# A change to a kernel

A Trainium2 kernel in raw Bass. Each change is traced through the code before it is run; then its result is given, and at the end why.

## The inputs

From the reference program:

~~~python
D_MODEL = 1024
BATCH = 1
SEQ = 4096
DEPTH = 1
DEC_BATCH = 8
DEC_SEQ = 16
PAST_LEN = 1024
CHUNK = 64
PLE_DIM = 256
H_A = 8
DK = 64
DV = 64
W_A = H_A * DV
QKV_A = 2 * H_A * DK + H_A * DV
CONV_W = 4
H_B = 8
D_B = 64
W_B = H_B * D_B
LEFT_CHUNKS = 8
BAND_PAST = LEFT_CHUNKS * CHUNK
MAX_REL = 128
N_REL = 2 * MAX_REL + 1
D_MIX = W_A + W_B
SPLIT_SIZES = (QKV_A, H_A, H_A, W_A, W_B, W_B, W_B, W_B)
D_PROJ = sum(SPLIT_SIZES)
EPS = 1e-6
kernel_name = 'hybrid_gdn_chunkband_streaming_step'
_drawn_inputs = setup_inputs
def setup_inputs(seed: int = 0) -> dict:
    key = jax.random.key(seed)
    ks = jax.random.split(key, 24)
    f32 = jnp.float32
    def nrm(k, shape, s):
        return jax.random.normal(k, shape, f32) * s
    wc = min(BAND_PAST, PAST_LEN)
    dt = jnp.exp(jax.random.uniform(ks[12], (DEPTH, H_A), f32, math.log(1e-3), math.log(1e-1)))
    return {
        'x_prompt': nrm(ks[0], (BATCH, SEQ, D_MODEL), 1.0),
        'x_sample': nrm(ks[1], (DEC_BATCH, DEC_SEQ, D_MODEL), 1.0),
        'state_conv': nrm(ks[2], (DEPTH, DEC_BATCH, CONV_W - 1, QKV_A), 1.0),
        'state_gdn': nrm(ks[3], (DEPTH, DEC_BATCH, H_A, DK, DV), 0.3),
        'cache_k': nrm(ks[4], (DEPTH, DEC_BATCH, wc, H_B, D_B), 1.0),
        'cache_v': nrm(ks[5], (DEPTH, DEC_BATCH, wc, H_B, D_B), 1.0),
        'p_prompt': nrm(ks[6], (DEPTH, BATCH, SEQ, PLE_DIM), 1.0),
        'p_sample': nrm(ks[7], (DEPTH, DEC_BATCH, DEC_SEQ, PLE_DIM), 1.0),
        'ln_g': 1.0 + nrm(ks[8], (DEPTH, D_MODEL), 0.05),
        'w_in': nrm(ks[9], (DEPTH, D_MODEL, D_PROJ), D_MODEL ** -0.5),
        'conv_w': nrm(ks[10], (DEPTH, CONV_W, QKV_A), CONV_W ** -0.5),
        'a_log': jnp.log(jax.random.uniform(ks[11], (DEPTH, H_A), f32, 1.0, 16.0)),
        'dt_bias': dt + jnp.log(-jnp.expm1(-dt)),
        'gdn_norm_g': 1.0 + nrm(ks[13], (DEPTH, DV), 0.05),
        'q_norm_g': 1.0 + nrm(ks[14], (DEPTH, D_B), 0.05),
        'k_norm_g': 1.0 + nrm(ks[15], (DEPTH, D_B), 0.05),
        'rel_bias': nrm(ks[16], (DEPTH, H_B, N_REL), 0.5),
        'w_out': nrm(ks[17], (DEPTH, D_MIX, D_MODEL), D_MIX ** -0.5),
        'w_ple_proj': nrm(ks[18], (DEPTH, PLE_DIM, D_MODEL), PLE_DIM ** -0.5),
        'ple_norm_g': 1.0 + nrm(ks[19], (DEPTH, D_MODEL), 0.05),
        'w_ple_gate': nrm(ks[20], (DEPTH, D_MODEL, D_MODEL), D_MODEL ** -0.5),
    }
def setup_inputs(seed=0):
    import zlib
    import numpy as np
    out = dict(_drawn_inputs(seed))
    spreads = {}
    factors = {'cache_k': 2.782,
     'gdn_norm_g': 3.034,
     'q_norm_g': 8.0,
     'rel_bias': 5.279,
     'ple_norm_g': 3.501}
    for name, (base, spread) in spreads.items():
        noise = np.random.default_rng([zlib.crc32(name.encode()), seed]).standard_normal(out[name].shape)
        drawn = base * np.exp(spread * noise) if base else spread * noise
        out[name] = jnp.asarray(drawn.astype(out[name].dtype))
    for name, factor in factors.items():
        out[name] = (out[name] * factor).astype(out[name].dtype)
    return out
~~~

## The kernel

This version passes the check below. Parts that the changes do not touch are left out, as marked.

~~~python
from contextlib import ExitStack
import concourse.bass as bass
import numpy as np
from concourse import mybir
F32 = mybir.dt.float32
F32R = mybir.dt.float32r
ACT = mybir.ActivationFunctionType
ALU = mybir.AluOpType
AX = mybir.AxisListType
P = 128
EPS = 1e-6
class Phase:
# ... lines 13 to 15 left out
    def sb(self, name, shape, dt=F32):
        return self.stack.enter_context(self.nc.sbuf_tensor(name, shape, dt))
    def ps(self, name, shape, dt=F32):
        return self.stack.enter_context(self.nc.psum_tensor(name, shape, dt))
    def sem(self, name):
        self.sems.append(self.nc.alloc_semaphore(name=name))
        return self.sems[-1]
# ... lines 23 to 28 left out
    for sem, value in regs:
# ... lines 30 to 56 left out
    D, KT, QKV = s.D, s.D // P, s.QKV
# ... lines 58 to 60 left out
    HA, N, HALO, TAPS = s.HA, 2 * P, s.CONVW - 1, s.CONVW
    C = s.DV
# ... lines 63 to 67 left out
    PAIRS = HA // 2
# ... lines 69 to 74 left out
        ph = Phase(nc, stack)
# ... lines 76 to 84 left out
        raw = [ph.sb(f"a_raw{i}", [P, HALO + N]) for i in range(RING)]
# ... lines 86 to 94 left out
        ident = ph.sb("a_ident", [P, P])
# ... lines 96 to 108 left out
        psB = ph.ps("a_psB", [P, 512])
        psG = [ph.ps(f"a_psG{i}", [P, 512]) for i in range(4)]
        psAB = ph.ps("a_psAB", [P, 512])
        psK = ph.ps("a_psK", [P, 512])
# ... lines 113 to 120 left out
        w_in = [ph.sem(f"a_w_in{i}") for i in range(SLOTS)]
# ... lines 122 to 152 left out
        stored = [ph.sem(f"a_stored{i}") for i in range(2)]
# ... lines 154 to 668 left out
    C = 64
    HALF = C // 2
# ... lines 671 to 674 left out
    v, g, e, sp = [], [], [], []
# ... lines 676 to 738 left out
    when, at, left = {}, {k: 0 for k in lists}, {k: 0.0 for k in lists}
# ... lines 740 to 756 left out
def project_b(nc, d, s):
    D, KT = s.D, s.D // P
    TILES = s.SEQ // P + 1
    W = s.HB * s.DB
    ZA, Q, K, V, ZB = range(5)
    FIRST = s.QKV + 2 * s.HA
    H, DB = s.HB, s.DB
    C, HA = s.DV, s.HA
# ... lines 765 to 767 left out
    LOADS = (Q, K, V, ZA, ZB)
# ... lines 769 to 794 left out
    with ExitStack() as stack:
        ph = Phase(nc, stack)
# ... lines 797 to 802 left out
        ROWS = 3
        rows = [ph.sb(f"b_rows{i}", [P, W]) for i in range(ROWS)]
# ... lines 805 to 811 left out
        M = [ph.sb(f"b_M{i}", [P, C, C]) for i in range(3)]
        E = ph.sb("b_E", [P, C, C])
# ... lines 814 to 818 left out
        rk, krow, ketr = (ph.sb(f"b_{k}", [P, C]) for k in ("rk", "krow", "ketr"))
# ... lines 820 to 829 left out
        w_in = [ph.sem(f"b_w_in{i}") for i in range(STAGES)]
# ... lines 831 to 843 left out
        stored = [ph.sem(f"b_stored{i}") for i in range(ROWS)]
# ... lines 845 to 874 left out
        def staged(seg, k):
            m = KT * (LOADS.index(seg) - 2) + k
            if m < 0:
                there = M[2 if seg == Q else 1][:, 8 * k:8 * (k + 1), :].rearrange("p a b -> p (a b)")
# ... lines 879 to 882 left out
        def recurrence(eng, counter, tmp, n, j, first, last, made, col=None):
            N, U = matrices(n)
# ... lines 885 to 914 left out
        def _(sp):
# ... lines 916 to 919 left out
            def load_w(seg, k):
                m = KT * (LOADS.index(seg) - 2) + k
                if m >= STAGES:
# ... lines 923 to 929 stand in the diff
                    sp.wait_ge(gained, gains.index(u) + 1)
# ... lines 931 to 935 left out
                sp.dma_start(d.rows_b[t * P:(t + 1) * P, seg * W:(seg + 1) * W], rows[u % ROWS][:, :])\
                    .then_inc(stored[u % ROWS], 16)
# ... lines 938 to 1014 left out
        def _(pool):
# ... lines 1016 to 1020 left out
            def solve(u):
                for step in plan["g"].get(u, ()):
                    kind, n, x = (step + (0, 0))[:3]
                    N, U = matrices(n)
# ... lines 1025 to 1159 left out
        def _(v):
# ... lines 1161 to 1169 left out
            def solve(u):
                for step in plan["v"].get(u, ()):
                    kind, n, x = (step + (0, 0))[:3]
                    N, U = matrices(n)
# ... lines 1174 to 1262 left out
def delta_masks(stream):
# ... lines 1264 to 1266 left out
    ok = j <= i
    tables = [np.where(ok, 0, -BIG), np.where(ok & (i // stream == j // stream), 0, -BIG), np.eye(P), -level(1)]
    tables += [level(b) for b in LEVELS]
    tables += [(j // stream == i) | (i - P // stream == j // stream % 2)]
    return np.ascontiguousarray(np.stack(tables, 1).astype(np.float32))
def delta(nc, d, s):
    NT = s.SEQ // P
    NCH = 2 * NT
# ... lines 1275 to 1283 stand in the diff
            return [ph.sb(f"d_{name}{i}", shape) for i in range(n)]
        ident = ph.sb("d_ident", [P, P])
        gain = ph.sb("d_gain", [P, C])
        exponent = ph.sb("d_exponent", [P, H])
# ... lines 1288 to 1321 stand in the diff
        g_gt = ph.sem("d_g_gt")
        conv_in = [ph.sem(f"d_conv_in{i}") for i in range(3)]
        c_in = [ph.sem(f"d_c_in{i}") for i in range(BUFS)]
# ... lines 1325 to 1331 stand in the diff
        s_vt = ph.sem("d_s_vt")
        g_qd = ph.sem("d_g_qd")
# ... lines 1334 to 1337 left out
        s_vn = ph.sem("d_s_vn")
        t_ds = ph.sem("d_t_ds")
        v_state = ph.sem("d_v_state")
        s_sgt = ph.sem("d_s_sgt")
        t_o = ph.sem("d_t_o")
        s_o = ph.sem("d_s_o")
        s_osq = ph.sem("d_s_osq")
        v_oss = ph.sem("d_v_oss")
        v_floor = ph.sem("d_v_floor")
        g_var = ph.sem("d_g_var")
        g_orn = ph.sem("d_g_orn")
        g_zg = ph.sem("d_g_zg")
        g_o1 = ph.sem("d_g_o1")
# ... lines 1351 to 1362 stand in the diff
        block = stack.enter_context(nc.Block())
        @block.sync
        def _(sp):
            sp.dma_start(gain[:, :], d.gdn_g.partition_broadcast(P)).then_inc(consts, 16)
            sp.dma_start(gt_all[:, :, :], d.gt.partition_broadcast(P)).then_inc(consts, 16)
# ... lines 1368 to 1374 stand in the diff
            def load(t):
                b, z = t % BUFS, t % ZBUFS
                if t >= BUFS:
                    sp.wait_ge(t_o, 2 * 2 * (t - BUFS + 1))
                    sp.wait_ge(g_qd, t - BUFS + 1)
                ok = c_in[b]
                for e in range(2):
# ... lines 1382 to 1400 stand in the diff
                load(t)
            for t in range(NT):
                if t >= 2:
                    store(t - 2)
                if t % 2 == 1 and t // 2 + 3 < NT // 2:
# ... lines 1406 to 1408 left out
            store(NT - 2)
            store(NT - 1)
            sp.wait_ge(v_state, 2 + 2 * NCH)
            last = S[NCH % 2]
            for e in range(2):
                sp.dma_start(d.gdn_p.rearrange("(a e) k v -> e k a v", e=2)[e], last[e * C:(e + 1) * C, :, :])\
# ... lines 1415 to 1421 stand in the diff
            g.memset(exponent[:, :], -0.5).then_inc(filled, 1)
            g.wait_ge(filled, 3)
            g.wait_ge(consts, 32)
            for e in range(2):
                half = slice(e * C, (e + 1) * C)
                g.tensor_copy(gt[half, :, :], gt_all[half, :, e * PAIRS:(e + 1) * PAIRS]).then_inc(g_gt, 1)
                g.wait_ge(g_gt, e + 1)
            def scaled(t):
                b = t % BUFS
                loaded(g, t)
                if t >= 2:
                    g.wait_ge(t_qs, 2 * 2 * (t - 1))
                g.tensor_tensor(Qd[t % 2][:, :, :].rearrange("p a (c i) -> p c a i", c=2),
# ... lines 1435 to 1456 stand in the diff
            for t in range(NT):
                gate(t)
                if t + 1 < NT:
# ... lines 1460 to 1462 left out
            out_norm(NT - 1)
# ... lines 1464 to 1492 stand in the diff
                    e.wait_ge(v_state, 2 * n + x + 1)
                    for p in (2 * x, 2 * x + 1):
                        e.activation(sgt[:, p, :], old[:, p, :], ACT.Copy, scale=gt[:, slot(n), p:p + 1]).then_inc(s_sgt, 1)
            e.wait_ge(g_gt, 2)
            values(0)
            for n in range(NCH):
# ... lines 1499 to 1505 left out
                if n % 2 == 1 and t + 1 < NT:
                    values(t + 1)
            out_rows(NCH - 1)
            out_square(NT - 1)
# ... lines 1510 to 1593 stand in the diff
        def _(v):
# ... lines 1595 to 1621 stand in the diff
                for x in range(2):
                    two = slice(2 * x, 2 * x + 2)
                    v.wait_ge(t_ds, 2 * n + x + 1)
# ... lines 1625 to 1654 stand in the diff
def delta_sample(nc, d, s, cache):
    H, C = s.HA, s.DV
    PAIRS, GH = H // 2, H // 2
    W = H * C
    NS, TS = s.DECB, s.DECT
    NL = LEVELS.index(TS)
    G, TAPS, HALO = s.QKV // P, s.CONVW, s.CONVW - 1
    R = NS * HALO
    BANK = 512
    RQ = 2 * TS
# ... lines 1665 to 1685 left out
    with ExitStack() as stack:
        ph = Phase(nc, stack)
        masks = ph.sb("e_masks", [P, M_OWN + 1, P])
        ident = ph.sb("e_ident", [P, P])
# ... lines 1690 to 1703 left out
        za = ph.sb("e_za", [P, W])
# ... lines 1705 to 1708 left out
        eg, bg, td, et, oss, ovar, orn = (ph.sb(f"e_{k}", [P, H]) for k in ("eg", "bg", "td", "et", "oss", "ovar", "orn"))
        gt = ph.sb("e_gt", [P, H, NS])
        qn, kn, kb, vb, r1, r, vg, o = (ph.sb(f"e_{k}", [P, W]) for k in ("qn", "kn", "kb", "vb", "r1", "r", "vg", "o"))
        vn, out, osq = r1, qn, sq[:, 0, :]
        KT = ph.sb("e_KT", [P, PAIRS, P])
# ... lines 1714 to 1719 left out
        S = ph.sb("e_S", [P, PAIRS, NS, P])
        sgt = ph.sb("e_sgt", [P, PAIRS * NS, C])
        S_new = work[:, :].rearrange("p (a b c) -> p a b c", a=PAIRS, b=NS)
        vg2 = DT[:, :, :].rearrange("p h n -> p (h n)").rearrange("p (x w) -> p x w", x=2)
        ps = [ph.ps(f"e_ps{i}", [P, BANK]) for i in range(8)]
        raw_in = ph.sem("e_raw_in")
        last_in = ph.sem("e_last_in")
        loaded = ph.sem("e_loaded")
# ... lines 1728 to 1731 left out
        s_ok = ph.sem("e_s_ok")
# ... lines 1733 to 1739 stand in the diff
            eng.wait_ge(t_ok, after(T_STEPS, name))
# ... lines 1741 to 1746 left out
        def heads(x):
            return x.rearrange("p (h c) -> p h c", h=H)
        def pairs(x):
# ... lines 1750 to 1757 left out
        def _(sp):
# ... lines 1759 to 1766 left out
            with nc.allow_non_contiguous_dma(reason="a row of decays and betas per token, once"):
                sp.dma_start(gb[:, 0:H], d.gcT[:, at].rearrange("h t -> t h")).then_inc(loaded, 16)
                sp.dma_start(gb[:, H:], d.betaT[:, at].rearrange("h t -> t h")).then_inc(loaded, 16)
                for b in range(NS):
                    end = s.SEQ + (b + 1) * TS - 1
                    sp.dma_start(g_end[b * TS:(b + 1) * TS, :], d.gcT[:, end].partition_broadcast(TS)).then_inc(loaded, 16)
# ... lines 1773 to 1779 stand in the diff
                    sp.dma_start(S[e * C:(e + 1) * C, p, :, e * C:(e + 1) * C],
# ... lines 1781 to 1783 left out
            sp.dma_start(d.rel_ext, ext[:, :]).then_inc(stored, 16)
            for_s(sp, "out p 2")
            sp.dma_start(d.conv_s, out_s[:, :]).then_inc(stored, 16)
            sp.dma_start(d.conv_p, out_p[:, :]).then_inc(stored, 16)
            for_v(sp, f"S {QUADS - 1}")
            for p in range(PAIRS):
# ... lines 1790 to 1797 stand in the diff
            g.memset(exponent[:, :], -0.5).then_inc(g_ok, 1)
            g.memset(S[:, :, :, :], 0.0).then_inc(g_ok, 1)
# ... lines 1800 to 1802 left out
            g.tensor_scalar(var[:, 0:H], ssq[:, 0:H], float(C), float(C) * EPS, ALU.mult, ALU.add).then_inc(g_ok, 1)
            g.tensor_scalar(var[:, H:], ssq[:, H:], 1.0, EPS, ALU.mult, ALU.add).then_inc(g_ok, 1)
# ... lines 1805 to 1815 left out
            g.tensor_scalar(ovar[:, :], oss[:, :], 1.0 / C, EPS, ALU.mult, ALU.add).then_inc(g_ok, 1)
# ... lines 1817 to 1819 left out
        def _(pe):
# ... lines 1821 to 1826 left out
            def per_head(bank, g, left, rhs):
                for j in range(GH):
                    h = g * GH + j
                    last = nc.tensor.matmul(ps[bank][:, j * P:(j + 1) * P], left(h), rhs(h), start=True, stop=True)
                last.then_inc(t_ok, 1)
# ... lines 1832 to 1836 left out
            for g in range(G):
                cols = slice(g % 4 * P, (g % 4 + 1) * P)
# ... lines 1839 to 2064 left out
    NT = s.SEQ // P
    H, C = s.HB, s.DB
    PAIRS, W = H // 2, H * C
# ... lines 2068 to 2074 left out
        ph = Phase(nc, stack)
# ... lines 2076 to 2092 left out
        ident = ph.sb("f_ident", [P, P])
# ... lines 2094 to 2098 left out
        psO = ph.ps("f_psO", [P, PAIRS * P])
# ... lines 2100 to 2119 left out
        stored = [ph.sem(f"f_stored{i}") for i in range(2)]
# ... lines 2121 to 2126 left out
        def keys(a):
            back = min(a.t, BACK)
            return a.t - back, back + 1
# ... lines 2130 to 2391 left out
    BUFS = 3
    def __init__(self, nc, stack, s):
        W, KT = s.HB * s.DB, s.BAND // P
        def sb(name, shape):
            return stack.enter_context(nc.sbuf_tensor(name, shape, F32))
        self.rows = sb("g_rows", [P, 2 * W])
# ... lines 2398 to 2400 left out
        self.rows_in, self.zb_in = nc.alloc_semaphore(name="g_rows_in"), nc.alloc_semaphore(name="g_zb_in")
# ... lines 2402 to 2411 left out
        W, C, TS = s.HB * s.DB, s.DB, s.DECT
# ... lines 2413 to 2421 left out
    NS, TS = s.DECB, s.DECT
    H, C = s.HB, s.DB
    PAIRS, W = H // 2, H * C
# ... lines 2425 to 2429 left out
    BUFS = cache.BUFS
    HALF = KEYS // 2
    assert H * TS == P
    with ExitStack() as stack:
        ph = Phase(nc, stack)
        ph.sems += cache.sems
        rows, zb, k, v_ = cache.rows, cache.zb, cache.k, cache.v
# ... lines 2437 to 2448 left out
        heads = ph.sb("g_heads", [P, H])
        own, own_inv = ph.sb("g_own", [P, 2]), ph.sb("g_own_inv", [P, 2])
        part, both = ph.sb("g_part", [P, C]), ph.sb("g_both", [P, C])
        ident, anti = ph.sb("g_ident", [P, P]), ph.sb("g_anti", [P, P])
# ... lines 2453 to 2455 left out
        psO = ph.ps("g_psO", [P, 512])
# ... lines 2457 to 2459 left out
        rows_in, zb_in, k_in, v_in = cache.rows_in, cache.zb_in, cache.k_in, cache.v_in
# ... lines 2461 to 2465 left out
        stored = ph.sem("g_stored")
# ... lines 2467 to 2511 left out
            def turned(b):
                e.wait_ge(turn_ps, b + 1)
                if b:
                    e.wait_ge(o_ps, b)
                e.activation(probT[:, :, :], turn[:, 0:KT * P].rearrange("p (k n) -> p k n", k=KT), ACT.Copy)\
                    .then_inc(probT_ok, 1)
# ... lines 2518 to 2537 left out
            def keys(b):
                pe.wait_ge(k_in[b % BUFS], 16 * (b // BUFS + 1))
                for p in range(PAIRS):
                    done = PAIRS // 2 * b + p // 2
                    if done:
                        pe.wait_ge((kT_even, kT_odd)[p % 2], done)
                    for j in range(KT):
                        last = nc.tensor.transpose(ps_k[p % 2][:, j * P:(j + 1) * P], k[b % BUFS][:, j, p * P:(p + 1) * P],
                                                   ident[:, :])
                    last.then_inc(kT_ps, 1)
# ... lines 2548 to 2657 left out
def combine(nc, d, s):
    D, MIX = s.D, 2 * s.HB * s.DB
    PT = s.PLE // P
    PAIRS = s.SEQ // (2 * P)
    BANK = 512
    KQ = D // 2 // P
# ... lines 2664 to 2673 left out
    SUMS = {"b": ((3, 3), (5, 5)), "a": ((5, 2), (4, 4))}
# ... lines 2675 to 2695 left out
    at = {x: n for n, x in enumerate(units)}
# ... lines 2697 to 2702 left out
        before = [n for n in uses[i] if units[n][0] < r]
        return max(before) + 1 if before else 0
    def places(x):
        return ((SUM_TO[x], ALU.add),) if x in SUMS else PUT[x]
# ... lines 2707 to 2716 left out
    with ExitStack() as stack:
        ph = Phase(nc, stack)
# ... lines 2719 to 2729 left out
        rows = [ph.sb(f"h_rows{i}", [P, 2, D]) for i in range(2)]
# ... lines 2731 to 2735 left out
        ident = ph.sb("h_ident", [P, P])
# ... lines 2737 to 2741 left out
        raw = [raw_11[:, :, :], rows[1][:, :, :].rearrange("p a (b c) -> p (a b) c", c=BANK), raw_21[:, :, :], spare[:, :, :]]
# ... lines 2743 to 2750 left out
        q_in = [ph.sem(f"h_q_in{q}") for q in range(4)]
# ... lines 2752 to 2756 left out
        rows_in = [ph.sem(f"h_rows_in{i}") for i in range(2)]
# ... lines 2758 to 2762 left out
        turned, prod = ph.sem("h_turned"), ph.sem("h_prod")
# ... lines 2764 to 2773 left out
        def tokens(r):
            first = (r - S1 - 1 if gated(r) else r) * 2 * P
            return first, 1 if sample(r) else 2
# ... lines 2777 to 2783 left out
        def _(sp):
            def load_rows(r):
# ... lines 2786 to 2789 left out
                sp.dma_start(rows[b][:, 0:n, :], by_tile(d.h if gated(r) else d.mixed, r)).then_inc(rows_in[b], 16)
            def load_x(r):
                if r >= 2:
                    sp.wait_ge(h_out[r % 2], 16 * (r // 2))
# ... lines 2794 to 2812 stand in the diff
            load_rows(1)
            for r in range(S1 + 1):
                if r + 2 <= S1 + 1:
                    sp.wait_ge(turned, r + 2)
# ... lines 2817 to 2836 left out
            for r in range(S1 + 1, S2 + 1):
# ... lines 2838 to 2841 left out
                for a in ((1, 0) if n == 2 else (0,)):
                    sp.wait_ge(y_ok, max(done_at[r, 2 * a], done_at[r, 2 * a + 1]))
                    first = tokens(r)[0] + a * P
                    there = d.y_s if sample(r) else d.y_p[first:first + P, :]
# ... lines 2846 to 3218 left out
def build(nc, args, outs, s, masks, columns):
    d = Dram()
    (x_prompt, x_sample, state_conv, state_gdn, cache_k, cache_v, p_prompt, p_sample, ln_g, w_in, conv_w, a_log,
     dt_bias, gdn_norm_g, q_norm_g, k_norm_g, rel_bias, w_out, w_ple_proj, ple_norm_g, w_ple_gate) = args
# ... lines 3223 to 3228 stand in the diff
    d.gdn_g, d.q_g, d.k_g, d.rel = gdn_norm_g[0], q_norm_g[0], k_norm_g[0], rel_bias[0]
    d.w_out, d.w_ple, d.ple_g, d.w_gate = w_out[0], w_ple_proj[0], ple_norm_g[0], w_ple_gate[0]
# ... lines 3231 to 3236 left out
    def scratch(name, shape):
        return nc.dram_tensor(name, shape, F32, kind="Internal").ap()
# ... lines 3239 to 3241 left out
    NCH, NT = s.SEQ // s.DV, s.SEQ // P
    d.qkvB = scratch("qkvB", [NT // 2, P, s.QKV // P, 2 * P])
    d.kq = scratch("kq", [NCH, s.HA, 2, s.DV, s.DV])
    d.UQ = scratch("UQ", [2, s.DV, NT, s.HA, 2, s.DV])
    d.gcC, d.betaC, d.ketr = (scratch(k, [NCH, s.HA, s.DV]) for k in ("gcC", "betaC", "ketr"))
    d.krow, d.qrow = (scratch(k, [NCH, s.HA, s.DV]) for k in ("krow", "qrow"))
    d.gt = scratch("gt", [NCH, s.HA])
    d.ssqT = scratch("ssqT", [s.HA, s.SEQ])
    d.lastT = scratch("lastT", [s.QKV, s.CONVW - 1])
    d.rawT_s = scratch("rawT_s", [s.QKV, P])
    d.mixed = scratch("mixed", [T, 2 * s.HB * s.DB])
# ... lines 3253 to 3257 left out
    d.rows_b = scratch("rows_b", [T, 5 * s.HB * s.DB])
# ... lines 3259 to 3267 left out
def columns_first(rows):
    T, N = rows.shape
    tiles = np.reshape(rows, (T // P, P, N // P, P))
# ... lines 3271 to 3276 stand in the diff
    out["pT_s"] = columns_first(np.reshape(inputs["p_sample"][0], (s.DECB * s.DECT, s.PLE)))
    return out
def sizes(inputs):
    s = Sizes()
    _, s.SEQ, s.D = inputs["x_prompt"].shape
    s.DECB, s.DECT, _ = inputs["x_sample"].shape
    _, s.CONVW, s.QKV = inputs["conv_w"].shape
    s.HA = inputs["a_log"].shape[1]
# ... lines 3285 to 3287 left out
    s.DV = inputs["gdn_norm_g"].shape[1]
# ... lines 3289 to 3292 left out
def kernel(**inputs):
# ... lines 3294 to 3297 left out
    outputs = [(1, s.SEQ, s.D), (s.DECB, s.DECT, s.D), (1, 1, s.CONVW - 1, s.QKV), (1, 1, s.HA, s.DV, s.DV),
# ... lines 3299 to 3306 left out
    columns = {name: nc.dram_tensor(f"in_{name}", a.shape, F32, kind="ExternalInput").ap() for name, a in laid.items()}
# ... lines 3308 to 3311 left out
~~~

## The check

Each version is built for the chip and then run in the instruction-level simulator with its race detector on. The run must end, and the outputs must be finite and agree with the reference within bounds. A version can fail by a data race, a semaphore race, a deadlock, NaN or inf, wrong values, a read of memory that it has not written, or a refusal by the build. The simulator fills memory that was never written with NaN and refuses most reads of bytes that still belong to an earlier tile. The race detector takes semaphore waits and drains, with what follows from them, as order. Queue order serves between TensorE's matmuls and transposes, except in the row-tile case below; on another engine it does not order a compute instruction's write after an earlier compute instruction's read, whatever the distance. It also counts as data races, when nothing orders them, two engines on one PSUM bank and 32-partition quadrant, reads included; two matmuls from different row tiles of one tiling mode into one bank and quadrant; and two Pool instructions in which different Q7 cores both read or both write the same 16 partitions, the cores being counted from each operand's start partition. A wait on an engine's compute instruction covers its earlier compute instructions. Most reads of SBUF or PSUM bytes last written under another tensor's name are refused, padding included.

## Change 1, to the kernel above

~~~diff
--- before.py
+++ after.py
@@ -923,7 +923,8 @@
                     sp.wait_ge(w_lo_ok, 2 * KT + m - STAGES + 1)
                 there, ok, count = staged(seg, k)
                 at = FIRST + seg * W
-                sp.dma_start(there, d.w_in[k * P:(k + 1) * P, at:at + W]).then_inc(ok, 16)
+                src = d.w_za[k * P:(k + 1) * P, :] if seg == ZA else d.w_in[k * P:(k + 1) * P, at:at + W]
+                sp.dma_start(there, src).then_inc(ok, 16)
             def store(u):
                 n, seg = units[u]
                 if u in gains:
@@ -1275,9 +1276,9 @@
     H, C = s.HA, s.DV
     PAIRS = H // 2
     W = H * C
-    HW = W // 2
+    HALF = W // 2
     BUFS, ZBUFS = 6, 8
-    LOADS = 3
+    LOADS = 4
     with ExitStack() as stack:
         ph = Phase(nc, stack)
         def some(name, shape, n=BUFS):
@@ -1288,34 +1289,32 @@
         gt_all = ph.sb("d_gt_all", [P, NCH, H])
         gt = ph.sb("d_gt", [P, NCH, PAIRS])
         conv_T = some("conv_T", [P, 3 * PAIRS, 2 * P], 3)
-        UQ = some("UQ", [P, H, 2, C])
+        UQ = some("UQ", [P, 2, PAIRS, 2, C])
         sc = some("sc", [P, 2, PAIRS, C])
-        rows = ph.sb("d_rows", [3 * H, s.SEQ])
+        rows = ph.sb("d_rows", [3 * PAIRS, NCH, 2, C])
         za = some("za", [P, W], ZBUFS)
         Qd = some("Qd", [P, PAIRS, P], 2)
-        kt = some("kt", [P, W], 2)
-        vt = some("vt", [P, W], 2)
-        scal = ph.sb("d_scal", [P, NT, 3 * H])
-        key_gain = ph.sb("d_key_gain", [P, NT, H])
+        kt = some("kt", [P, 2, PAIRS, C], 2)
+        vt = some("vt", [P, 2, PAIRS, C], 2)
+        scal = ph.sb("d_scal", [P, NCH, 3 * PAIRS])
+        key_gain = ph.sb("d_key_gain", [P, NCH, PAIRS])
         S = some("S", [P, PAIRS, C], 2)
         sgt = ph.sb("d_sgt", [P, PAIRS, C])
-        r = ph.sb("d_r", [P, W])
-        vn = ph.sb("d_vn", [P, W])
-        o = some("o_rows", [P, W], 2)
+        r = some("r", [P, PAIRS, C], 2)
+        vn = some("vn", [P, PAIRS, C], 2)
+        o = some("o_rows", [P, 2, PAIRS, C], 2)
         osq = ph.sb("d_osq", [P, W])
         oss = ph.sb("d_oss", [P, H])
-        floor = ph.sb("d_floor", [P, NT, H])
+        floor = ph.sb("d_floor", [P, NCH, PAIRS])
         ovar = ph.sb("d_ovar", [P, H])
         orn = ph.sb("d_orn", [P, H])
         o1 = ph.sb("d_o1", [P, W])
         out = some("out", [P, W], 2)
         psA = ph.ps("d_psA", [P, W])
         psB = ph.ps("d_psB", [P, W])
-        psC = [ph.ps(f"d_psC{i}", [P, 2, W]) for i in range(2)]
-        psS = [x[:, :, 0:2 * C].rearrange("p e (a c) -> p e a c", a=2) for x in psC]
-        psV = [x[:, 0, 2 * C:6 * C] for x in psC]
-        psD = [x[:, 1, 2 * C:4 * C].rearrange("p (a c) -> p a c", a=2) for x in psC]
-        psO = ph.ps("d_psO", [P, 2, W])[:, :, 0:PAIRS * C].rearrange("p e (a c) -> p e a c", a=PAIRS)
+        psC = [ph.ps(f"d_psC{i}", [P, W]) for i in range(2)]
+        psS, psV, psD = ([x[:, m * 2 * C:(m + 1) * 2 * C].rearrange("p (a c) -> p a c", a=2) for x in psC] for m in range(3))
+        psO = [ph.ps(f"d_psO{i}", [P, W])[:, 0:HALF].rearrange("p (a c) -> p a c", a=PAIRS) for i in range(2)]
         consts = ph.sem("d_consts")
         filled = ph.sem("d_filled")
         cleared = ph.sem("d_cleared")
@@ -1325,7 +1324,8 @@
         za_in = [ph.sem(f"d_za_in{i}") for i in range(ZBUFS)]
         rows_in = ph.sem("d_rows_in")
         t_rows = ph.sem("d_t_rows")
-        t_prep = ph.sem("d_t_prep")
+        t_vp = ph.sem("d_t_vp")
+        t_kp = ph.sem("d_t_kp")
         v_scal = ph.sem("d_v_scal")
         v_key = ph.sem("d_v_key")
         v_kt = ph.sem("d_v_kt")
@@ -1351,12 +1351,13 @@
         g_out = ph.sem("d_g_out")
         stored = [ph.sem(f"d_stored{i}") for i in range(2)]
         state_out = ph.sem("d_state_out")
-        def heads(x):
-            return x.rearrange("p (a e c) -> p e a c", a=PAIRS, e=2)
-        def per_head(x):
-            return x.rearrange("p (e a) -> p e a", e=2).unsqueeze(3).to_broadcast([P, 2, PAIRS, C])
+        def flat(x):
+            return x[:, :, :, :].rearrange("p c a i -> p (c a i)")
+        def by_head(x):
+            return x.rearrange("p (h i) -> p h i", i=C)
         def raw(t):
             return conv_T[t // 2 % 3][:, :, t % 2 * P:(t % 2 + 1) * P]
+        EVEN_ODD = [slice(e * C, (e + 1) * C) for e in range(2)]
         def loaded(eng, t):
             eng.wait_ge(conv_in[t // 2 % 3], 16 * (t // 6 + 1))
             eng.wait_ge(c_in[t % BUFS], 16 * LOADS * (t // BUFS + 1))
@@ -1368,7 +1369,8 @@
             qrow = d.qrow.rearrange("(a e n) h i -> a e n h i", e=2, n=16)
             def load_raw(x):
                 if x >= 3:
-                    sp.wait_ge(t_prep, 2 * (x - 2))
+                    sp.wait_ge(t_vp, 4 * (x - 2))
+                    sp.wait_ge(t_kp, 4 * (x - 2))
                     sp.wait_ge(g_qd, 2 * (x - 2))
                     sp.wait_ge(t_sk, 2 * 2 * 2 * (x - 2))
                 sp.dma_start(conv_T[x % 3][:, :, :], d.qkvB[x]).then_inc(conv_in[x % 3], 16)
@@ -1382,19 +1384,30 @@
                     half = slice(e * C, (e + 1) * C)
                     sp.dma_start(sc[b][half, :, :, :],
                                  qrow[t // 16, :, t % 16, e * PAIRS:(e + 1) * PAIRS].partition_broadcast(C)).then_inc(ok, 16)
-                sp.dma_start(UQ[b][:, :, :, :], d.UQ[:, :, t].rearrange("e j h x i -> (e j) h x i")).then_inc(ok, 16)
+                for e in range(2):
+                    sp.dma_start(UQ[b][e * C:(e + 1) * C, :, :, :, :].rearrange("j c a x i -> j c (a x i)"),
+                                 d.UQ[:, :, t, e * PAIRS:(e + 1) * PAIRS].rearrange("c j a x i -> j c (a x i)")).then_inc(ok, 16)
                 if t >= ZBUFS:
                     sp.wait_ge(g_out, t - ZBUFS + 1)
-                sp.dma_start(za[z][:, :], d.rows_b[t * P:(t + 1) * P, 0:W]).then_inc(za_in[z], 16)
+                for e in range(2):
+                    there = za[z][e * C:(e + 1) * C, :].rearrange("i (c w) -> i c w", c=2)
+                    sp.dma_start(there, tokens(d.rows_b, t, e)).then_inc(za_in[z], 16)
+            def tokens(x, t, e):
+                return x[t * P:(t + 1) * P, e * HALF:(e + 1) * HALF].rearrange("(c i) w -> i c w", c=2)
             def store(t):
                 sp.wait_ge(g_out, t + 1)
-                sp.dma_start(d.mixed[t * P:(t + 1) * P, 0:W], out[t % 2][:, :]).then_inc(stored[t % 2], 16)
+                for e in range(2):
+                    here = out[t % 2][e * C:(e + 1) * C, :].rearrange("i (c w) -> i c w", c=2)
+                    sp.dma_start(tokens(d.mixed, t, e), here).then_inc(stored[t % 2], 16)
             for n in range(NCH // 16):
-                for first, src in ((0, d.ketr), (2 * H, d.krow)):
-                    there = rows[first:first + H, n // 2 * 32 * C:(n // 2 + 1) * 32 * C]
-                    sp.dma_start(there.rearrange("h (c e i) -> h c e i", e=2, i=C)[:, :, n % 2, :],
-                                 src[16 * n:16 * (n + 1)].rearrange("c h i -> h c i")).then_inc(rows_in, 16)
-            sp.dma_start(rows[H:2 * H, :], d.ssqT).then_inc(rows_in, 16)
+                for first, src in ((0, d.ketr), (2 * PAIRS, d.krow)):
+                    there = rows[first:first + PAIRS, n // 2 * 32:(n // 2 + 1) * 32].rearrange("a (c x) e i -> a c x e i", x=2)
+                    for e in range(2):
+                        sp.dma_start(there[:, :, n % 2, e, :], src[16 * n:16 * (n + 1), e * PAIRS:(e + 1) * PAIRS]
+                                     .rearrange("c a i -> a c i")).then_inc(rows_in, 16)
+            for e in range(2):
+                sp.dma_start(rows[PAIRS:2 * PAIRS, :, e, :], d.ssqT[e * PAIRS:(e + 1) * PAIRS, :]
+                             .rearrange("a (n i) -> a n i", i=C)).then_inc(rows_in, 16)
             for t in range(BUFS):
                 if t % 2 == 0:
                     load_raw(t // 2)
@@ -1415,7 +1428,7 @@
                     .then_inc(state_out, 16)
             sp.wait_ge(state_out, 32)
             for b in range(2):
-                sp.wait_ge(stored[b], 16 * (NT // 2))
+                sp.wait_ge(stored[b], 32 * (NT // 2))
         @block.gpsimd
         def _(g):
             identity(g, ident, filled)
@@ -1435,22 +1448,23 @@
                                 raw(t)[:, 0:PAIRS, :].rearrange("p a (c i) -> p c a i", c=2),
                                 sc[b][:, :, :, :], ALU.mult).then_inc(g_qd, 1)
             def gate(t):
-                z = za[t % ZBUFS][:, :].rearrange("p (h c) -> p h c", h=H)
-                g.wait_ge(za_in[t % ZBUFS], 16 * (t // ZBUFS + 1))
+                z = by_head(za[t % ZBUFS][:, :])
+                g.wait_ge(za_in[t % ZBUFS], 32 * (t // ZBUFS + 1))
                 g.tensor_tensor(z, z, gain[:, :].unsqueeze(1).to_broadcast([P, H, C]), ALU.mult).then_inc(g_zg, 1)
             def out_norm(t):
                 g.wait_ge(v_oss, t + 1)
-                g.tensor_tensor(ovar[:, :], oss[:, :], floor[:, t, :], ALU.add).then_inc(g_var, 1)
+                g.tensor_tensor(ovar[:, :], oss[:, :], floor[:, 2 * t:2 * t + 2, :].rearrange("p c a -> p (c a)"), ALU.add).then_inc(g_var, 1)
                 g.wait_ge(g_var, t + 1)
                 g.tensor_tensor(orn[:, :], ovar[:, :], exponent[:, :], ALU.pow).then_inc(g_orn, 1)
                 g.wait_ge(g_orn, t + 1)
                 if t:
                     g.wait_ge(g_out, t)
-                g.tensor_tensor(heads(o1[:, :]), heads(o[t % 2][:, :]), per_head(orn[:, :]), ALU.mult).then_inc(g_o1, 1)
+                g.tensor_tensor(by_head(o1[:, :]), by_head(flat(o[t % 2])), orn[:, :].unsqueeze(2).to_broadcast([P, H, C]), ALU.mult)\
+                    .then_inc(g_o1, 1)
                 g.wait_ge(g_o1, t + 1)
                 g.wait_ge(g_zg, t + 1)
                 if t >= 2:
-                    g.wait_ge(stored[t % 2], 16 * (t // 2))
+                    g.wait_ge(stored[t % 2], 32 * (t // 2))
                 g.tensor_tensor(out[t % 2][:, :], o1[:, :], za[t % ZBUFS][:, :], ALU.mult).then_inc(g_out, 1)
             scaled(0)
             g.wait_ge(v_floor, 1)
@@ -1464,29 +1478,27 @@
         @block.scalar
         def _(e):
             def values(t):
-                e.wait_ge(t_prep, t + 1)
+                e.wait_ge(t_vp, 2 * (t + 1))
                 if t >= 2:
                     e.wait_ge(v_r, 2 * 2 * (t - 1))
-                e.activation(vt[t % 2][:, :], psB[:, :], ACT.Copy).then_inc(s_vt, 1)
+                e.activation(flat(vt[t % 2]), psB[:, :], ACT.Copy).then_inc(s_vt, 1)
             def new_values(n):
-                c = slice(n % 2 * C, (n % 2 + 1) * C)
                 for x in range(2):
-                    at = slice(x * HW, (x + 1) * HW)
                     e.wait_ge(t_tr, 2 * n + x + 1)
                     if n >= 2:
                         e.wait_ge(t_o, 2 * (n - 2) + x + 1)
-                    e.activation(vn[c, at], psV[x][c, :], ACT.Copy).then_inc(s_vn, 1)
+                    e.activation(vn[n % 2][:, 2 * x:2 * x + 2, :], psV[x], ACT.Copy).then_inc(s_vn, 1)
             def out_rows(n):
-                t, c = n // 2, slice(n % 2 * C, (n % 2 + 1) * C)
+                t = n // 2
                 e.wait_ge(t_o, 2 * (n + 1))
                 if n % 2 == 0 and t >= 2:
                     e.wait_ge(g_o1, t - 1)
-                e.activation(heads(o[t % 2][c, :]), psO[c, :, :, :], ACT.Copy).then_inc(s_o, 1)
+                e.activation(o[t % 2][:, n % 2, :, :], psO[n % 2], ACT.Copy).then_inc(s_o, 1)
             def out_square(t):
                 e.wait_ge(s_o, 2 * (t + 1))
                 if t:
                     e.wait_ge(v_oss, t)
-                e.activation(osq[:, :], o[t % 2][:, :], ACT.Square, scale=float(C) ** -0.5).then_inc(s_osq, 1)
+                e.activation(osq[:, :], flat(o[t % 2]), ACT.Square, scale=float(C) ** -0.5).then_inc(s_osq, 1)
             def decayed(n):
                 old = S[n % 2]
                 for x in range(2):
@@ -1510,84 +1522,93 @@
         @block.tensor
         def _(pe):
             pe.wait_ge(filled, 2)
-            def prepare(t):
-                b = t % BUFS
+            def turned(out, t, first, c):
+                for p in range(PAIRS):
+                    for rows_e in EVEN_ODD:
+                        last = nc.tensor.matmul(out[rows_e, (c * PAIRS + p) * C:(c * PAIRS + p + 1) * C],
+                                                raw(t)[rows_e, first + p, c * C:(c + 1) * C], ident[rows_e, rows_e], start=True, stop=True)
+                return last
+            def turn_values(t, c):
                 loaded(pe, t)
                 if t:
-                    pe.wait_ge(v_kt, t)
                     pe.wait_ge(s_vt, t)
-                for p in range(PAIRS):
-                    nc.tensor.transpose(psA[:, p * P:(p + 1) * P], raw(t)[:, PAIRS + p, :], ident[:, :])
-                for p in range(PAIRS):
-                    last = nc.tensor.transpose(psB[:, p * P:(p + 1) * P], raw(t)[:, 2 * PAIRS + p, :], ident[:, :])
-                last.then_inc(t_prep, 1)
+                turned(psB, t, 2 * PAIRS, c).then_inc(t_vp, 1)
+            def turn_keys(t, c):
+                if t:
+                    pe.wait_ge(v_kt, 2 * (t - 1) + c + 1)
+                turned(psA, t, PAIRS, c).then_inc(t_kp, 1)
             def places(n):
                 c = n % 2
-                return n // 2, slice(c * C, (c + 1) * C), S[n % 2]
+                return n // 2, c, slice(c * C, (c + 1) * C), S[n % 2]
             def half_heads(x):
-                return [(p, e, 2 * p + e, slice((2 * p + e) * C, (2 * p + e + 1) * C), slice(e * C, (e + 1) * C))
-                        for p in (2 * x, 2 * x + 1) for e in range(2)]
+                return [(p, p - 2 * x, rows_e) for p in (2 * x, 2 * x + 1) for rows_e in EVEN_ODD]
             def keys_state(n, x):
-                t, c, old = places(n)
+                t, c, cols, old = places(n)
                 pe.wait_ge(v_state, 2 * n + x + 1)
-                for p, e, h, at, rows_e in half_heads(x):
-                    last = nc.tensor.matmul(psS[x][c, e, p - 2 * x, :], raw(t)[rows_e, PAIRS + p, c], old[rows_e, p, :],
+                for p, a, rows_e in half_heads(x):
+                    last = nc.tensor.matmul(psS[x][rows_e, a, :], raw(t)[rows_e, PAIRS + p, cols], old[rows_e, p, :],
                                             start=True, stop=True)
                 last.then_inc(t_sk, 1)
             def queries_state(n, x):
-                t, c, old = places(n)
+                t, c, cols, old = places(n)
                 if x == 0:
                     pe.wait_ge(g_qd, t + 1)
                     if n >= 2:
                         pe.wait_ge(s_o, n - 1)
-                for p, e, h, at, rows_e in half_heads(x):
-                    last = nc.tensor.matmul(psO[c, e, p, :], Qd[t % 2][rows_e, p, c], old[rows_e, p, :], start=p == 0, stop=False)
+                for p, a, rows_e in half_heads(x):
+                    last = nc.tensor.matmul(psO[c][rows_e, p, :], Qd[t % 2][rows_e, p, cols], old[rows_e, p, :], start=p == 0, stop=False)
                 last.then_inc(t_qs, 1)
             def solved(n, x):
-                t, c, old = places(n)
+                t, c, cols, old = places(n)
                 pe.wait_ge(v_r, 2 * n + x + 1)
-                for p, e, h, at, rows_e in half_heads(x):
-                    to = slice((h - 4 * x) * C, (h - 4 * x + 1) * C)
-                    last = nc.tensor.matmul(psV[x][c, to], UQ[t % BUFS][c, e * PAIRS + p, 0, :], r[c, at], start=True, stop=True)
+                for p, a, rows_e in half_heads(x):
+                    last = nc.tensor.matmul(psV[x][rows_e, a, :], UQ[t % BUFS][rows_e, c, p, 0, :], r[c][rows_e, p, :], start=True, stop=True)
                 last.then_inc(t_tr, 1)
             def outputs(n, x):
-                t, c, old = places(n)
+                t, c, cols, old = places(n)
                 pe.wait_ge(s_vn, 2 * n + x + 1)
                 pe.wait_ge(t_qs, 2 * n + 2)
-                for p, e, h, at, rows_e in half_heads(x):
-                    last = nc.tensor.matmul(psO[c, e, p, :], UQ[t % BUFS][c, e * PAIRS + p, 1, :], vn[c, at], start=False, stop=p == PAIRS - 1)
+                for p, a, rows_e in half_heads(x):
+                    last = nc.tensor.matmul(psO[c][rows_e, p, :], UQ[t % BUFS][rows_e, c, p, 1, :], vn[c][rows_e, p, :],
+                                            start=False, stop=p == PAIRS - 1)
                 last.then_inc(t_o, 1)
             def new_state(n, x):
-                t, c, old = places(n)
+                t, c, cols, old = places(n)
                 pe.wait_ge(s_vn, 2 * n + x + 1)
-                if x == 0 and n % 2 == 0:
-                    pe.wait_ge(v_kt, t + 1)
-                for p, e, h, at, rows_e in half_heads(x):
-                    last = nc.tensor.matmul(psD[x][rows_e, p - 2 * x, :], kt[t % 2][c, at], vn[c, at], start=True, stop=True)
+                if x == 0:
+                    pe.wait_ge(v_kt, n + 1)
+                for p, a, rows_e in half_heads(x):
+                    last = nc.tensor.matmul(psD[x][rows_e, a, :], kt[t % 2][rows_e, c, p, :], vn[c][rows_e, p, :], start=True, stop=True)
                 last.then_inc(t_ds, 1)
-            pe.wait_ge(rows_in, 16 * (1 + NCH // 8))
-            for t in range(NT):
-                to = (psA, psB)[t // (NT // 2)]
-                at = t % (NT // 2) * 3 * H
-                last = nc.tensor.transpose(to[:, at:at + 3 * H], rows[:, t * P:(t + 1) * P], ident[0:3 * H, 0:3 * H])
+            pe.wait_ge(rows_in, 16 * (2 + NCH // 4))
+            for n in range(NCH):
+                to = (psA, psB)[n // NT]
+                at = n % NT * 3 * PAIRS
+                last = nc.tensor.transpose(to[:, at:at + 3 * PAIRS], rows[:, n, :, :].rearrange("k e i -> k (e i)"),
+                                           ident[0:3 * PAIRS, 0:3 * PAIRS])
             last.then_inc(t_rows, 1)
             pe.wait_ge(v_scal, 2)
-            prepare(0)
+            for c in range(2):
+                turn_values(0, c)
+            for c in range(2):
+                turn_keys(0, c)
             for n in range(NCH):
+                ahead = n // 2 + 1
                 keys_state(n, 0)
                 keys_state(n, 1)
                 queries_state(n, 0)
+                queries_state(n, 1)
+                if ahead < NT:
+                    (turn_values, turn_keys)[n % 2](ahead, 0)
                 solved(n, 0)
-                queries_state(n, 1)
                 solved(n, 1)
                 if n:
                     outputs(n - 1, 0)
+                    outputs(n - 1, 1)
                 new_state(n, 0)
-                if n:
-                    outputs(n - 1, 1)
                 new_state(n, 1)
-                if n % 2 == 0 and n // 2 + 1 < NT:
-                    prepare(n // 2 + 1)
+                if ahead < NT:
+                    (turn_values, turn_keys)[n % 2](ahead, 1)
             outputs(NCH - 1, 0)
             outputs(NCH - 1, 1)
         @block.vector
@@ -1595,27 +1616,25 @@
             for x in range(2):
                 v.memset(S[0][:, 2 * x:2 * x + 2, :], 0.0).then_inc(v_state, 1)
             v.wait_ge(v_state, 2)
-            def keys(t):
-                v.wait_ge(t_prep, t + 1)
-                if t >= 2:
-                    v.wait_ge(t_ds, 2 * 2 * (t - 1))
-                v.tensor_tensor(heads(kt[t % 2][:, :]), heads(psA[:, :]), per_head(scal[:, t, 0:H]), ALU.mult).then_inc(v_kt, 1)
+            def keys(n):
+                t, c = n // 2, n % 2
+                v.wait_ge(t_kp, n + 1)
+                if n >= 4:
+                    v.wait_ge(t_ds, 2 * (n - 3))
+                v.tensor_tensor(kt[t % 2][:, c, :, :], by_head(psA[:, c * HALF:(c + 1) * HALF]),
+                                scal[:, n, 0:PAIRS].unsqueeze(2).to_broadcast([P, PAIRS, C]), ALU.mult).then_inc(v_kt, 1)
             def residual(n):
-                t, c = n // 2, slice(n % 2 * C, (n % 2 + 1) * C)
+                t, c = n // 2, n % 2
                 for x in range(2):
-                    at = slice(x * HW, (x + 1) * HW)
                     v.wait_ge(t_sk, 2 * n + x + 1)
-                    if n % 2 == 0:
+                    if c == 0:
                         v.wait_ge(s_vt, t + 1)
                     if n >= 2:
                         v.wait_ge(t_tr, 2 * (n - 2) + x + 1)
                     for a in range(2):
-                        for e in range(2):
-                            p = 2 * x + a
-                            cols = slice((2 * p + e) * C, (2 * p + e + 1) * C)
-                            h = e * PAIRS + p
-                            op = v.scalar_tensor_tensor(r[c, cols], psS[x][c, e, a, :], key_gain[c, t, h:h + 1], vt[t % 2][c, cols],
-                                                        ALU.mult, ALU.add)
+                        p = 2 * x + a
+                        op = v.scalar_tensor_tensor(r[c][:, p, :], psS[x][:, a, :], key_gain[:, n, p:p + 1], vt[t % 2][:, c, p, :],
+                                                    ALU.mult, ALU.add)
                     op.then_inc(v_r, 1)
             def state(n):
                 new = S[(n + 1) % 2]
@@ -1625,30 +1644,29 @@
                     v.wait_ge(s_sgt, 4 * n + 2 * (x + 1))
                     if n:
                         v.wait_ge(t_qs, 2 * (n - 1) + x + 1)
-                    v.tensor_tensor(new[:, two, :], sgt[:, two, :], psD[x][:, :, :], ALU.add).then_inc(v_state, 1)
+                    v.tensor_tensor(new[:, two, :], sgt[:, two, :], psD[x], ALU.add).then_inc(v_state, 1)
             def out_sums(t):
                 v.wait_ge(s_osq, t + 1)
                 if t:
                     v.wait_ge(g_var, t)
-                v.tensor_reduce(oss[:, :].rearrange("p (e a) -> p e a", e=2), heads(osq[:, :]), AX.X, ALU.add).then_inc(v_oss, 1)
+                v.tensor_reduce(oss[:, :], by_head(osq[:, :]), AX.X, ALU.add).then_inc(v_oss, 1)
             v.wait_ge(t_rows, 1)
-            part = NT // 2
             for i, src in enumerate((psA, psB)):
-                v.tensor_copy(scal[:, i * part:(i + 1) * part, :].rearrange("p t h -> p (t h)"), src[:, 0:part * 3 * H])\
+                v.tensor_copy(scal[:, i * NT:(i + 1) * NT, :].rearrange("p n k -> p (n k)"), src[:, 0:NT * 3 * PAIRS])\
                     .then_inc(v_scal, 1)
             v.wait_ge(v_scal, 2)
-            v.tensor_scalar(floor[:, :, :], scal[:, :, H:2 * H], C * EPS, C * EPS * EPS, ALU.mult, ALU.add).then_inc(v_floor, 1)
-            v.tensor_scalar(key_gain[:, :, :], scal[:, :, 2 * H:], -1.0, None, ALU.mult).then_inc(v_key, 1)
+            v.tensor_scalar(floor[:, :, :], scal[:, :, PAIRS:2 * PAIRS], C * EPS, C * EPS * EPS, ALU.mult, ALU.add).then_inc(v_floor, 1)
+            v.tensor_scalar(key_gain[:, :, :], scal[:, :, 2 * PAIRS:], -1.0, None, ALU.mult).then_inc(v_key, 1)
             v.wait_ge(v_key, 1)
             keys(0)
             for n in range(NCH):
                 t = n // 2
                 residual(n)
-                if n % 2 == 1 and t + 1 < NT:
-                    keys(t + 1)
+                if n % 2 == 1 and t:
+                    out_sums(t - 1)
                 state(n)
-                if n % 2 == 0 and t:
-                    out_sums(t - 1)
+                if n + 1 < NCH:
+                    keys(n + 1)
             out_sums(NT - 1)
 def after(steps, name):
     return steps.index(name) + 1
@@ -1733,7 +1751,7 @@
         v_ok = ph.sem("e_v_ok")
         g_ok = ph.sem("e_g_ok")
         stored = ph.sem("e_stored")
-        LOADS = 6 + NS
+        LOADS = 7 + NS
         RAW = TAPS + 2
         GC = G // 3
         def for_t(eng, name):
@@ -1773,7 +1791,9 @@
             sp.dma_start(gcB[:, :, :], d.gcT[:, at].partition_broadcast(P)).then_inc(loaded, 16)
             sp.dma_start(masks[:, :, :], d.masks).then_inc(loaded, 16)
             sp.dma_start(gain[:, :], d.gdn_g.partition_broadcast(P)).then_inc(loaded, 16)
-            sp.dma_start(za[:, :], d.rows_b[at, 0:W]).then_inc(loaded, 16)
+            for e in range(2):
+                sp.dma_start(za[:, :].rearrange("r (a e c) -> r a e c", e=2, c=C)[:, :, e, :],
+                             d.rows_b[at, e * W // 2:(e + 1) * W // 2].rearrange("r (a c) -> r a c", c=C)).then_inc(loaded, 16)
             for_g(sp, "state 0")
             for p in range(PAIRS):
                 for e in range(2):
@@ -1790,8 +1810,10 @@
                 sp.dma_start(d.gdn_s[:, 2 * p:2 * p + 2].rearrange("b e k v -> (e k) b v"), S_new[:, p, :, :])\
                     .then_inc(stored, 16)
             for_v(sp, "out")
-            sp.dma_start(d.mixed[at, 0:W], out[:, :]).then_inc(stored, 16)
-            sp.wait_ge(stored, 16 * (PAIRS + 4))
+            for e in range(2):
+                sp.dma_start(d.mixed[at, e * W // 2:(e + 1) * W // 2].rearrange("r (a c) -> r a c", c=C),
+                             out[:, :].rearrange("r (a e c) -> r a e c", e=2, c=C)[:, :, e, :]).then_inc(stored, 16)
+            sp.wait_ge(stored, 16 * (PAIRS + 5))
         @block.gpsimd
         def _(g):
             identity(g, ident, g_ok)
@@ -2794,19 +2816,20 @@
                 n = tokens(r)[1]
                 src = d.x_s.rearrange("(a p) c -> p a c", p=P) if sample(r) else by_tile(d.x_p, r)
                 sp.dma_start(acc[r % 2][:, 0:n, :], src).then_inc(x_in[r % 2], 16)
-            def load_quarter(w, q):
+            def load_quarter(w, q, heads=False):
                 kh, nh = q // 2 * KQ * P, q % 2 * BANK
-                sp.dma_start(raw[q], w[kh:kh + KQ * P, nh:nh + BANK].rearrange("(k p) c -> p k c", p=P)).then_inc(q_in[q], 16)
+                src = d.w_out_a[0:KQ * P, nh:nh + BANK] if heads and q < 2 else w[kh:kh + KQ * P, nh:nh + BANK]
+                sp.dma_start(raw[q], src.rearrange("(k p) c -> p k c", p=P)).then_inc(q_in[q], 16)
             def load_p(r):
                 n = tokens(r)[1]
                 src = d.pT_s.rearrange("(a p) c -> p a c", p=P) if sample(r) else by_tile(d.pT_p, r)
                 sp.dma_start(pT[:, 0:n, :], src).then_inc(p_in, 16)
             load_rows(0)
-            load_quarter(d.w_out, 0)
-            load_quarter(d.w_out, 3)
+            load_quarter(d.w_out, 0, True)
+            load_quarter(d.w_out, 3, True)
             load_x(0)
-            load_quarter(d.w_out, 1)
-            load_quarter(d.w_out, 2)
+            load_quarter(d.w_out, 1, True)
+            load_quarter(d.w_out, 2, True)
             load_x(1)
             sp.dma_start(gain[:, :], d.ple_g.partition_broadcast(P)).then_inc(consts, 16)
             sp.wait_ge(turned, 1)
@@ -3223,6 +3246,7 @@
     d.x_p, d.x_s = x_prompt[0], x_sample.rearrange("b t c -> (b t) c")
     d.xT_p, d.xT_s = columns["xT_p"], columns["xT_s"]
     d.pT_p, d.pT_s = columns["pT_p"], columns["pT_s"]
+    d.w_za, d.w_out_a = columns["w_za"], columns["w_out_a"]
     d.ln_g, d.w_in, d.conv_w, d.a_log, d.dt_bias = ln_g[0], w_in[0], conv_w[0], a_log[0], dt_bias[0]
     d.state_conv, d.state_gdn, d.cache_k, d.cache_v = state_conv[0], state_gdn[0], cache_k[0], cache_v[0]
     d.p_p, d.p_s = p_prompt[0, 0], p_sample[0].rearrange("b t c -> (b t) c")
@@ -3271,6 +3295,12 @@
     return np.ascontiguousarray(np.transpose(tiles, (0, 3, 2, 1)).reshape(T, N))
 def laid_out(inputs, s):
     out = {}
+    pairs, half = s.HA // 2, s.HA * s.DV
+    first = s.QKV + 2 * s.HA
+    za = np.reshape(inputs["w_in"][0][:, first:first + half], (s.D, pairs, 2, s.DV))
+    out["w_za"] = np.ascontiguousarray(np.transpose(za, (0, 2, 1, 3)).reshape(s.D, half))
+    mix = np.reshape(inputs["w_out"][0][0:half], (pairs, 2, s.DV, s.D))
+    out["w_out_a"] = np.ascontiguousarray(np.transpose(mix, (1, 0, 2, 3)).reshape(half, s.D))
     out["xT_p"] = columns_first(inputs["x_prompt"][0])
     out["xT_s"] = columns_first(np.reshape(inputs["x_sample"], (s.DECB * s.DECT, s.D)))
     out["pT_p"] = columns_first(inputs["p_prompt"][0, 0])
~~~

### Trace

1. Hunks in order.
   - project_b `load_w`: the ZA source becomes `d.w_za`.
   - delta constants: `HW` becomes `HALF`, and `LOADS` goes from 3 to 4.
   - delta buffers: UQ, rows, kt, vt, scal, key_gain, r, vn, o and floor are reshaped to (e, token in chunk) partitions. psC becomes one bank each, psO two tensors, and `t_prep` splits into `t_vp` and `t_kp`.
   - delta sync: split loads and stores, with counts of 32 for za and stored.
   - delta gpsimd, scalar, tensor and vector: the new layout, with chunk-wise turns.
   - delta_sample: za and mixed go through e-major DRAM columns, LOADS is 7+NS, and the stored count is PAIRS+5.
   - combine: the first half of w_out is read from `w_out_a`.
   - build and laid_out: two permuted weights.

2. Sizes: H=8, PAIRS=4, C=64, W=512, HALF=256, NT=32, NCH=64. psA, psB, psC0, psC1, psO0 and psO1 are allocated. A [P,512] F32 tensor is 2 KiB, so psA, psB and the two psC take four banks and the two psO take two, six in all. Before, psC took 2 banks each and psO took 2, eight in all. This fits. In psC the offsets are psS 0:128, psV 128:256 and psD 256:384, all in one bank per x.

3. Does sharing one bank among psS, psV and psD collide? PE writes psS[x](n) after `v_state` 2n+x+1, when Vector has read psD[x] of n-1. But ScalarE reads psV[x] after `t_tr`, and Vector reads psS after `t_sk`. PE writes psV[x](n) in `solved`, after `v_r` 2n+x+1. The inc sits on the last of two `scalar_tensor_tensor` ops, and a wait covers earlier instructions, so the psS reads are done. PE writes psD[x] in `new_state` after `s_vn` 2n+x+1, so the ScalarE read of psV is done. Vector reads psD after `t_ds`. The next psS write waits on `v_state` 2(n+1)+x+1, which that read increments. Each phase is chained in bank x.

4. TensorE writes from different row tiles into one bank and quadrant are the next question. For psS, output partitions rows_e and operand partitions rows_e give row tile e and column tile e. e=0 writes quadrants 0 and 1, and e=1 writes quadrants 2 and 3. The quadrants differ. Every group (`turned`, psS, psV, psD, psO) uses rows_e on both sides, so no two row tiles share a quadrant. The initial `rows` transposes use K=12 rows (one row tile at 0) and write all 128 partitions of psA and psB. Later `turned` e=1 writes quadrants 2 and 3 from row tile 64, but only after `v_scal` 2, which Vector raised after `t_rows`.

5. psO accumulation: `start=p == 0` clears the bits of the bank on the quadrants of that rows_e. For p=0, e=0 clears quadrants 0-1 and e=1 clears quadrants 2-3. Heads p=1..3 then overwrite on clear bits, and `outputs` accumulates. Columns p*64 are disjoint. Chunk c has its own tensor. With n and n-1 interleaved, queries_state(n) writes psO[n%2] while outputs(n-1) writes the other bank. The simulator follows written bits, so this holds.

6. psO against ScalarE: queries_state(n,0) waits `s_o` n-1 for n>=2, meaning out_rows(n-2), the previous user of psO[c]. The wait sits only at x==0, and x=1 follows on the queue. out_rows(n) waits `t_o` 2(n+1). Outputs to psO[(n-1)%2] and ScalarE's read of psO of n-2 use different banks. No overlap.

7. psB and psA turns. turn_values(t,c) for t>=1 waits `s_vt` t, so values(t-1) has read psB. values(t) waits `t_vp` 2(t+1). At even n, turn_values(ahead,0) and (ahead,1) run; at odd n, turn_keys(ahead,0) and (ahead,1). Ahead is n//2+1 both times. turn_keys(t,c) waits `v_kt` 2(t-1)+c+1, which is keys for chunk 2(t-1)+c. The bank question is psA: turn_keys(t,0) writes columns 0:256 of the bank while Vector may read columns 256:512 in keys(2(t-1)+1). For t=1 it waits `v_kt` 1 only. At n=1 on PE, turn_keys(1,0) follows queries_state(1,1) in the queue. Does something earlier require keys(1) done? keys(1) runs on Vector after state(0). keys_state(1,x) waits `v_state` 4, which state(0) raises just before keys(1). So keys(1) may be reading psA columns 256:512 while PE, after keys_state(1) and queries_state(1), writes psA columns 0:256.

8. Can a different wait close it? PE items before turn_keys(1,0) at n=1 are: keys_state(1,0/1) on `v_state` 3 and 4; queries_state(1,0) on `g_qd` 1; queries_state(1,1) with no wait; then turn_keys' own `v_kt` 2*0+0+1=1. The n=0 items include new_state(0,0) on `v_kt` 1, solved(0) on `v_r`, and `s_vn`. None requires `v_kt` 2. The first wait for it is new_state(1,0), `v_kt` 2, which comes after turn_keys(1,0). solved(1,0) waits `v_r` 3, residual(1), after keys(1) on Vector, but it also stands after the turn. The order therefore does not cover keys(1).

9. The reverse direction: could keys(1) be ordered before the turn by its own wait? keys(1) waits `t_kp` 2, reached in the prologue by turn_keys(0,1). It is then issued right after state(0) x=1. Vector's `v_state` 4 increment comes from the instruction before keys(1), so PE is released exactly when keys(1) starts. keys(1) reads 256 fp32 per partition from PSUM, hundreds of ns. PE runs 8 matmuls in keys_state(1) (4 released already by `v_state` 3) and 8 in queries_state, of N=64, then writes psA. The overlap is likely in time, and is unordered in any case. Same bank, same quadrants 0-3, PE write against Vector read: the check counts that as a data race, and the Trainium skill states that two engines on one bank and quadrant collide even with disjoint columns.

10. The prologue has a similar place: keys(0) waits `t_kp` 1 while PE's turn_keys(0,1) writes psA columns 256:512 with no wait at t=0. `v_scal` 2 is long past, and Vector reads psA columns 0:256 as soon as turn_keys(0,0) finishes. Vector must first finish floor and key_gain (`v_key` 1). These are short ops against the PE's 24 remaining matmuls, but nothing orders keys(0) against turn_keys(0,1). This one is met earlier, as a possible conflict.

11. Remaining places. The DMA counts: `loaded` takes 2 sc plus 2 UQ = 4 = LOADS. rows_in: 4 n × 2 × 2 = 16, plus 2, is 18 = 2+NCH//4. za is 32 per use and stored is 32. delta_sample adds one load, giving 7+NS, and one store, giving PAIRS+5. DMA balance looks sound: `rows` slices are three-dimensional.

12. The semantics: za, mixed and w_out_a share e-major head order; delta's osq reduces flat (c,a), matching floor's (c a); key_gain is indexed [:, n, p]. `ident[rows_e, rows_e]` is the identity at partition e*64. `load_quarter` q<2 covers rows 0:512. Values agree. r[c] reuse waits `t_tr` 2(n-2)+x+1 and vn[c] waits `t_o`; new_state(n-2) reading vn precedes outputs(n-2) on PE, so it is covered.

13. Semaphore cycle: turn_values(1,0) at n=0 waits `s_vt` 1, values(0), which needs only `t_vp` 2. No cycle shows. new_state(n) waits `v_kt` n+1; keys(n) runs after state(n-1) and needs `t_kp` n+1, issued at the preceding odd trip or before. No deadlock.

14. Ranking: the PSUM bank conflict on psA between Vector's `keys` and PE's `turn_keys` of the other half is unordered, in the prologue and again at each odd n. The per-half wait `2 * (t - 1) + c + 1` guards columns, not the bank. The forecast is a data race.

Verdict before the run: it fails with a data race (chance of passing: 8 in 100).

### Result

The version failed with a data race.

~~~text
PsumBankConflict: PSUM bank conflict (core 0): DVE READ(d_psA) and the earlier PE WRITE(d_psA) both use PSUM bank 0, partitions 0-31, and nothing orders them: the earlier instruction is PE instruction #9536 and engine DVE is only synchronized with PE instructions through #9529.
Prior Instruction I-24872 :  PE Matmult out=[dt.float32@d_psA_set+448:[[512, 64], [1, 64]]] in=[dt.float32@d_ident_set:[[128, 64], [1, 64]], dt.float32@d_conv_T0_set+1856:[[3072, 64], [1, 64]]] start_tensor_calc=True stop_tensor_calc=True tile_size=(64, 64) tile_position=(0, 0) 
Current Instruction I-29517 : DVE TensorTensor wait:S[d_t_kp]>=1 out=[dt.float32@d_kt0_set:[[512, 128], [1, 256]]] in=[dt.float32@d_psA_set:[[512, 128], [1, 256]], dt.float32@d_scal_set:[[768, 128], [1, 4], [0, 64]]] op=AluOpType.mult  update:S[d_v_kt]++1
~~~

## Trying a fix

Step 10 found it: `d_t_kp`>=1 covers PE through #9529, but #9536 at `d_psA` +448 is `turn_keys(0, 1)`, sharing bank 0 with the read in `keys(0)`. Both directions, steps 7 to 10, need waits on whole turns rather than column halves.

~~~diff
--- before.py
+++ after.py
@@ -1536,5 +1536,5 @@
             def turn_keys(t, c):
                 if t:
-                    pe.wait_ge(v_kt, 2 * (t - 1) + c + 1)
+                    pe.wait_ge(v_kt, 2 * t)
                 turned(psA, t, PAIRS, c).then_inc(t_kp, 1)
             def places(n):
@@ -1619,5 +1619,5 @@
             def keys(n):
                 t, c = n // 2, n % 2
-                v.wait_ge(t_kp, n + 1)
+                v.wait_ge(t_kp, 2 * (t + 1))
                 if n >= 4:
                     v.wait_ge(t_ds, 2 * (n - 3))
~~~

`keys` of a tile now starts after both of its turns, and the next tile's turns start after both reads, so bank 0 has one user at a time. The new risk is a wait cycle. At odd `n`, the turn needs `keys(n)`, which follows `state(n - 1)`; `keys(n + 1)` needs the turn that ends PE trip `n`. Both point backwards. The other banks look chained; a hidden value or layout fault remains possible. Chance of passing: 86 in 100.

The patched version passed the check.

The pass confirms that the waits answer the reported conflict; the reverse wait was not tested alone, and the patched version was not run on a chip. It cures the fault: `turn_keys` waits for both earlier reads and `keys` for both turns. What it gives up is permission for `keys` to read one half of `psA` during the other half's turn. The layout, the chunk-wise turns and all other lines of the change stay.

## Why change 1 failed

The rule comes from the PSUM page of the Trainium skill and from the check: two engines on one bank and quadrant must be ordered, even at disjoint columns.

The earlier kernel was protected because `prepare(t)` filled `psA` wholly before its one `t_prep` increment, and its next fill waited on `v_kt`.

A chip is exposed too: the page measures `PSUM_COLLISION`, with mostly wrong read data, when such accesses overlap. Whether they overlap here depends on timing, which was not measured.

The trace in hindsight. Step 10 decided it, with the prologue pair. Steps 7 and 8 are right that no wait orders the reverse direction, but the message does not reach it. Step 7's "`keys_state(1,x)` waits `v_state` 4" holds for x = 1 alone; x = 0 waits for 3, as step 8 has it.

Step 10's pattern is not confined to the prologue: at the end of an odd trip with another tile ahead, nothing orders `turn_keys(ahead, 1)` against `keys(n + 1)`, which waited only for the first half. The new wait in `keys` covers that place as well.

Step 1 is false where "UQ, rows, kt" are said to be "reshaped to (e, token in chunk) partitions": `rows` has 3·PAIRS = 12 partitions, with e and token on its free dimensions. Nothing later rests on it. Step 13 says that `values(0)` "needs only `t_vp` 2", but ScalarE first waits at `e.wait_ge(g_gt, 2)`; that wait closes no cycle. Steps 7 and 14 speak of every even or odd `n`, but at `n` 62 and 63 `ahead` is 32, which is not below `NT`, so no turn runs there. The time estimates in steps 9 and 10 were guesses.

The patched version's pass settles, for the simulator, the doubts on counts, `psC` bank sharing, permuted weights and deadlock.

To carry over. When a change splits one fill of a PSUM bank by columns into parts with a semaphore count each, check that another engine's access to one part is ordered against the writes of the other parts in the same quadrants, those of the same fill and those of the next, in the prologue and in the loop.
